# A change to a kernel

A Trainium2 kernel in raw Bass. Each change is traced through the code before it is run; then its result is given, and at the end why.

## The inputs

From the reference program:

~~~python
D_MODEL = 1024
BATCH = 1
SEQ = 512
DEPTH = 1
GROUP_HEADS = 4
HEAD_DIM = 64
GROUP_WIDTH = GROUP_HEADS * HEAD_DIM
N_GROUPS = 4
D_MIX = N_GROUPS * GROUP_WIDTH
IN_SIZES = (GROUP_WIDTH, GROUP_WIDTH, GROUP_WIDTH, GROUP_WIDTH, GROUP_HEADS, GROUP_HEADS, GROUP_WIDTH, GROUP_WIDTH, GROUP_WIDTH, GROUP_WIDTH, GROUP_WIDTH, GROUP_WIDTH, GROUP_WIDTH, GROUP_WIDTH, GROUP_WIDTH, GROUP_WIDTH)
N_IN = sum(IN_SIZES)
MLSTM_F_OFFSET = 4 * GROUP_WIDTH + GROUP_HEADS
MLSTM_CHUNK = 64
HGRN_CHUNK = 64
SCONV_WIDTH = 3
MOBA_BLOCK = 256
MOBA_TOPK = 3
MOBA_QCHUNK = 32
REL_BUCKETS = 32
REL_MAX_DIST = 128
N_MEM = 256
CROSS_HEADS = 4
CROSS_HEAD_DIM = 128
CROSS_WIDTH = CROSS_HEADS * CROSS_HEAD_DIM
D_FF = 2816
FFN_CONV_WIDTH = 3
RMS_EPS = 1e-6
NEG_BIG = -1e30
DEPTH_2 = 2
A_Q_HEADS = 8
A_KV_HEADS = 2
A_GROUP = A_Q_HEADS // A_KV_HEADS
A_WINDOW = 128
A_BLOCK = 128
B_HEADS = 8
GRID_W = 64
NA_KH = 8
NA_KW = 16
RET_HEADS = 8
RET_DK = D_MODEL // RET_HEADS
RET_CHUNK = 128
def setup_inputs(seed=0):
    out = dict(first_inputs(seed))
    for name, value in second_inputs(seed + 1).items():
        if name != "x":
            out[name + "_2"] = value
    return out
def setup_inputs(seed=0):
    import zlib
    import numpy as np
    out = dict(_drawn_inputs(seed))
    spreads = {}
    factors = {'mlstm_norm': 3.037,
     'hgrn_norm': 2.92,
     'ffn_conv_b': 8.0,
     'attn_norm_e_2': 8.0,
     'q_norm_a_2': 8.0,
     'k_norm_a_2': 8.0,
     'sink_a_2': 6.083,
     'q_norm_b_2': 8.0,
     'k_norm_b_2': 8.0,
     'rpb_b_2': 8.0,
     'ret_norm_o_2': 4.645,
     'ret_gn_o_2': 8.0,
     'mlp_norm_2': 3.254}
    for name, (base, spread) in spreads.items():
        noise = np.random.default_rng([zlib.crc32(name.encode()), seed]).standard_normal(out[name].shape)
        drawn = base * np.exp(spread * noise) if base else spread * noise
        out[name] = jnp.asarray(drawn.astype(out[name].dtype))
    for name, factor in factors.items():
        out[name] = (out[name] * factor).astype(out[name].dtype)
    return out
~~~

## The kernel

This version passes the check below. Parts that the changes do not touch are left out, as marked.

~~~python
from contextlib import ExitStack
import numpy as np
import concourse.bass as bass
from concourse import mybir
F32 = mybir.dt.float32
F32R = mybir.dt.float32r
U32 = mybir.dt.uint32
ALU = mybir.AluOpType
ACT = mybir.ActivationFunctionType
AX_X = mybir.AxisListType.X
AX_XY = mybir.AxisListType.XY
P = 128
D = 1024
KT = D // P
N = 512
T = N // P
M = 256
HD = 64
# ... lines 19 to 29 left out
U_EVEN_IN = 18
# ... lines 31 to 49 left out
ODD_HEADS = (range(0, RH // 2 + 1), range(RH // 2 + 1, RH))
# ... lines 51 to 60 left out
for _name, _count in ORDER:
# ... lines 62 to 74 left out
for _name, _w in (("norm_mix_pre", 8), ("norm_mix_post", 8), ("mem_norm", 8), ("norm_cross_pre", 8),
# ... lines 76 to 79 left out
                  ("sink", 8), ("dec_f", 8), ("dec_b", 8), ("gn", 16)):
    PCOL[_name] = _c
# ... lines 82 to 92 stand in the diff
def _constants():
    c = np.zeros((P, CONSTS), np.float32)
    i = np.arange(P)
    def at(name, w):
# ... lines 97 to 107 stand in the diff
    at("tri", P)[:] = np.where(i[None, :] >= i[:, None], 0.0, NEG)
# ... lines 109 to 117 stand in the diff
    q, k = np.arange(P)[:, None], np.arange(3 * P)[None, :]
    rel = k - P - q
# ... lines 120 to 128 left out
def build(nc, x_in, mem_in, w_in, par_in, con_in, moba_in, alibi_in, na_in, dist_in, out):
    with ExitStack() as ctx:
        def sb(name, shape, dt=F32):
            return ctx.enter_context(nc.sbuf_tensor(name, shape, dt))
        def sem(name):
            return ctx.enter_context(nc.semaphore(name))
        gemm_ps = ctx.enter_context(nc.psum_tensor("gemm_ps", [P, 2, N], F32))
        score_ps = ctx.enter_context(nc.psum_tensor("score_ps", [P, 2, N], F32))
        turn_ps = ctx.enter_context(nc.psum_tensor("turn_ps", [P, 2, N], F32))
        out_ps = ctx.enter_context(nc.psum_tensor("out_ps", [P, 2, N], F32))
        x = sb("x", [P, KT, N])
        xh = sb("xh", [P, KT, N], F32R)
        xl = sb("xl", [P, KT, N], F32R)
        raw_at = nc.sbuf_base
        raw = sb("raw", [P, RING, KT * P])
        wl = nc.alloc_sbuf_tensor_at("wl", [P, RING, KT * P], F32R, offset=raw_at)
        wh = sb("wh", [P, RING, KT * P], F32R)
# ... lines 146 to 162 stand in the diff
            return a.rearrange("p (b n) -> p b n", n=N)
        def c_(name, w, p0=0, p1=P):
            return con[p0:p1, CCOL[name]:CCOL[name] + w]
        ident = c_("ident", P)
        ones = c_("ones", P)
# ... lines 168 to 173 left out
        edge = region(28, 4)
        ones_row = arena[:, 42 * N:43 * N]
        conv_padded = arena[:, 24 * N:25 * N + 4]
        values1 = arena[:, 32 * N:34 * N].rearrange("p (t c) -> p t c", c=G)
        mixed = region(34, 2)
        mixed_m = region(41, 2)
        gates = arena[:, 36 * N:37 * N]
        gate_a, gate_b, gate_g = (arena[:, (37 + k) * N:(38 + k) * N] for k in range(3))
        moba_bias = region(20, 4)
        values_moba = arena[:, 4 * N:6 * N].rearrange("p (t c) -> p t c", c=G)
        def gated_scores(h, j):
            base = (arena[:, 28 * N:28 * N + 10 * P], arena[:, 40 * N:40 * N + 10 * P],
# ... lines 186 to 194 left out
        E_AQ, E_AK, E_AV, E_BQ, E_BK, E_BV = 0, 4, 5, 6, 10, 14
        proj2 = region(0, U_EVEN_IN)
# ... lines 197 to 204 left out
        head_in = [region(6 * s, 6) for s in range(2)]
        values_hl = [arena_r[:, a * N:(a + 2) * N].rearrange("p (t c) -> p t c", c=G) for a in (12, 14)]
        decay = arena[:, 16 * N:16 * N + 7 * P]
        ret_qk = (region(18, 2, F32R), region(20, 2, F32R))
        ret_w = [y_r[:, a * N:(a + T) * N].rearrange("p (b n) -> p b n", n=N) for a in (0, T)]
# ... lines 210 to 216 stand in the diff
            return FIRST["in"] + 1 + len(FIRST_BLOCKS) + i
        def ret_unit(h, u=0):
            half = 0 if h in ODD_HEADS[0] else 1
            steps = [p for row in HEAD_STEPS for p in row if p[0] in ODD_HEADS[half]]
            return FIRST[f"odd_in{half}"] + steps.index((h, u))
# ... lines 222 to 226 left out
        def pair_items(kind):
            items = []
            for b in range(2 if kind == "moba" else 4):
                for t in range(T):
# ... lines 231 to 234 left out
                    if kind == "moba":
                        it.update(q=proj1[:, A_Q + b, qs], k=proj1[:, A_K + b, ks], to=4 + b,
                                  bias=[moba_bias[:, 2 * b + s, (3 - t) * P:4 * P] for s in range(2)],
                                  v=[[values_moba[:, c, r] for c in range(lo, hi)] for r in heads])
                    elif kind == "window":
                        it.update(q=proj2[:, E_AQ + b, qs], k=proj2[:, E_AK, ks], to=b,
                                  bias=[alibi[:, 2 * b + s, (lo - t + 1) * P:(hi - t + 1) * P] for s in range(2)],
                                  sink=par[:, PCOL["sink"] + 2 * b:PCOL["sink"] + 2 * b + 2],
                                  v=[[values_a[:, c, s * HD:(s + 1) * HD] for c in range(lo, hi)] for s in range(2)])
                    else:
                        it.update(q=proj2[:, E_BQ + b, qs], k=proj2[:, E_BK + b, ks], to=4 + b, turned=True,
                                  bias=[na_bias[t][:, 2 * b + s, :] for s in range(2)],
# ... lines 247 to 259 left out
        SPREAD_ORDER = (0, 4, 1, 5, 2, 6, 3, 7)
# ... lines 261 to 274 left out
        mem_raw = arena[:, 28 * N:32 * N].rearrange("p (b m) -> p b m", m=M)
        mem_h = arena_r[:, 36 * N:40 * N].rearrange("p (b m) -> p b m", m=M)
        mem_l = arena_r[:, 0:4 * N].rearrange("p (b m) -> p b m", m=M)
        mem_rstd = arena[:, 40 * N:40 * N + M]
        mem_sq = tmp[:, 1, :].rearrange("p (s m) -> p s m", m=M)
# ... lines 280 to 287 stand in the diff
        moba_table_in = sem("moba_table_in")
        memory_in = sem("memory_in")
# ... lines 290 to 293 left out
        unit_split = sem("unit_split")
        unit_done = sem("unit_done")
        emptied = sem("emptied")
# ... lines 297 to 309 left out
        rstd_spread = sem("rstd_spread")
# ... lines 311 to 316 stand in the diff
        bias_added = sem("bias_added")
# ... lines 318 to 364 left out
            def take(s, by=1):
                taken[s] = taken.get(s, 0) + by
                eng.wait_ge(s, taken[s])
            return take, taken
        @block.sync
        def _(sp):
            sp.dma_start(par[:], par_in).then_inc(inputs_in, 16)
            sp.dma_start(x[:, 0, :], x_in[:, 0, :]).then_inc(x_in_sem[0], 16)
            sp.dma_start(x[:, 1, :], x_in[:, 1, :]).then_inc(x_in_sem[1], 16)
            sp.dma_start(con[:, 0:2 * P], con_in[:, 0:2 * P]).then_inc(inputs_in, 16)
            sp.dma_start(raw[:, 0, :], w_in[0:P, :]).then_inc(unit_in[0], 16)
            for b in range(2, KT):
                sp.dma_start(x[:, b, :], x_in[:, b, :]).then_inc(x_in_sem[b], 16)
            for k in range(1, RING):
                sp.dma_start(raw[:, k, :], w_in[k * P:(k + 1) * P, :]).then_inc(unit_in[k], 16)
            sp.dma_start(con[:, 2 * P:], con_in[:, 2 * P:]).then_inc(constants_in, 16)
            with sp.Fori(1, UNITS // RING) as i:
                for k in range(RING):
                    sp.wait_ge(unit_done, RING * i + (k + 1 - RING))
                    sp.dma_start(raw[:, k, :], w_in[bass.ds((RING * i + k) * P, P), :]).then_inc(unit_in[k], 16)
            for n in range(UNITS // RING * RING, UNITS):
                sp.wait_ge(unit_done, n + 1 - RING)
                sp.dma_start(raw[:, n % RING, :], w_in[n * P:(n + 1) * P, :]).then_inc(unit_in[n % RING], 16)
        @block.gpsimd
        def _(pool):
            def lower(k, high):
# ... lines 391 to 393 left out
                m.then_inc(unit_split, 1)
# ... lines 395 to 402 left out
        def _(pe):
# ... lines 404 to 426 left out
            def unit(n, h, l, nkt=KT, width=N):
                pe.wait_ge(unit_split, n + 1)
                if n >= 2:
                    pe.wait_ge(emptied, n - 1)
                products(n, nkt, h, l, width)
            def begun(n, first, end, h, l, o=None):
                pe.wait_ge(unit_split, n + 1)
                if o is None:
                    pe.wait_ge(emptied, n - 1)
# ... lines 436 to 442 left out
            def piece(n, o, first, end, h, l):
                for kt in range(first, end):
                    w = slice(kt * P, (kt + 1) * P)
                    pe.matmul(o, wh[:, n % RING, w], h[:, kt, :], start=(kt == 0), stop=False)
                    pe.matmul(o, wh[:, n % RING, w], l[:, kt, :], start=False, stop=False)
                    m = pe.matmul(o, wl[:, n % RING, w], h[:, kt, :], start=False, stop=(kt == KT - 1))
                if end == KT:
                    m.then_inc(unit_done, 1)
            def units(n0, count, h, l, nkt=KT, width=N, fresh=False, summing=False, summed=0, after=None):
                if fresh:
                    pe.wait_ge(unit_split, n0 + 1)
                    if n0 >= 2:
                        pe.wait_ge(emptied, n0 - 1)
# ... lines 456 to 463 left out
                if rounds:
                    with pe.Fori(0, rounds) as i:
                        for n in range(first, first + RING):
                            pe.wait_ge(unit_split, RING * i + (n + 1))
                            pe.wait_ge(emptied, RING * i + (n - 1))
                            products(n, nkt, h, l, width)
                for n in range(first + RING * rounds, n0 + count):
                    unit(n, h, l, nkt, width)
            def head_stat(b, squares, bank):
# ... lines 473 to 488 stand in the diff
                for kt in range(KT):
# ... lines 490 to 499 left out
                for n in (n0 + 2, n0 + 3):
                    pe.wait_ge(unit_split, n + 1)
                    piece(n, early_bank(n0, n), 0, KT, h, l)
            def next_unit(n, h, l):
                pe.wait_ge(unit_split, n + 1)
                pe.wait_ge(emptied, n - 3)
# ... lines 506 to 510 left out
            def whole_sum():
                take(square_added, KT - 1)
                pe.matmul(turn_ps[:, 0, :], ones, square_sum, start=True, stop=True).then_inc(square_used, 2)
            def token_sums(squares, first, last):
                for c in range(T):
                    col = CCOL["col"] + 4 - c
# ... lines 517 to 528 left out
            def spread_tokens():
                take(token_rstd_ready)
                for c in range(T):
                    m = pe.matmul(spread_rstd[:, c * P:(c + 1) * P], token_rstd[:, c:c + 1].broadcast_to([P, P]),
                                  ident, start=True, stop=True)
# ... lines 534 to 540 left out
            def turn_values(blocks):
                for i, a in enumerate(blocks):
# ... lines 543 to 546 left out
                    m.then_inc(turned_v, 1)
# ... lines 548 to 665 left out
            def turn_attended(b):
                for t in range(T):
                    m = pe.transpose(turn_ps[:, 0, t * P:(t + 1) * P], proj1[:, A_V + b, t * P:(t + 1) * P], ident)
                m.then_inc(turned_v, 1)
# ... lines 670 to 672 left out
            def mlstm():
# ... lines 674 to 696 left out
                pe.wait_ge(emptied, later_unit(FILL_START + 2 * len(FILL_LEVELS)))
                for i in range(2):
                    for t in range(T):
                        m = pe.transpose(gemm_ps[:, i, t * P:(t + 1) * P], proj1[:, M_V + i, t * P:(t + 1) * P], ident)
                    m.then_inc(turned_v, 1)
# ... lines 702 to 712 left out
                        turn_attended(0)
                m.then_inc(weights_used, 1)
                take(copied_v)
# ... lines 716 to 722 stand in the diff
                if i == 1:
                    pe.wait_ge(emptied, later_unit(BESIDE[0]) + 1)
                    take(rows_ready)
# ... lines 726 to 729 left out
                if i == 2:
                    take(spread_used, 2)
# ... lines 732 to 737 stand in the diff
                    pe.wait_ge(emptied, n)
                    products(n, KT, xh, xl, N, bank=0)
                if i == 6:
                    pe.wait_ge(emptied, later_unit(19) + 1)
# ... lines 742 to 752 stand in the diff
                    mix_rows(1, 0, 2)
                    mix_rows(0, 2, 4)
                if i == 10:
                    mix_rows(1, 2, 4)
            def mix_rows(u, first, end):
                n = FIRST["mix"] + u
                if first == 0:
                    pe.wait_ge(unit_split, n + 1)
# ... lines 761 to 773 left out
            def hgrn():
                pe.wait_ge(bias_added, 4)
                for i in range(2):
                    for t in range(T):
                        m = pe.transpose(turn_ps[:, i, t * P:(t + 1) * P], proj1[:, H_I + i, t * P:(t + 1) * P], ident)
                    m.then_inc(turned_v, 1)
# ... lines 780 to 788 left out
                def far(s, ps):
                    q1, q2, q3 = level_kq[1][1], edge[:, 0, :], edge[:, 1, :]
                    r = slice(s * HD, (s + 1) * HD)
                    for j, i, q in ((0, 1, q1), (1, 2, q1), (2, 3, q1), (0, 2, q2), (1, 3, q2), (0, 3, q3)):
                        bank, col = (0, i * P) if j == 0 else (1, (i if j == 1 else 0) * P)
# ... lines 794 to 835 left out
            def retention(h, s):
# ... lines 837 to 875 left out
                elif s == 4:
# ... lines 877 to 879 left out
                    else:
                        pe.matmul(turn_ps[:, 0, :], ones, sq[:, 0, :], start=True, stop=True).then_inc(square_used, 1)
# ... lines 882 to 914 left out
            pe.wait_ge(emptied, FIRST["memory"] + 8)
# ... lines 916 to 919 left out
            for n in range(FIRST["co"] + 1, FIRST["co"] + U_CO):
                pe.wait_ge(unit_split, n + 1)
                pe.wait_ge(emptied, n - 1)
# ... lines 923 to 942 left out
            even, even_out = FIRST["even_in"], FIRST["even_out"]
# ... lines 944 to 950 stand in the diff
            query_stat(1)
            query_stat(2)
# ... lines 953 to 965 stand in the diff
            take(spread_used)
            query_spread(1, score_ps[:, 0, :])
            take(spread_used)
            query_spread(2, score_ps[:, 1, :])
            piece(even + 7, gemm_ps[:, 0, :], 4, KT, xh, xl)
            take(spread_used, 2)
# ... lines 972 to 978 stand in the diff
                    m = pe.transpose(gemm_ps[:, 1, t * P:(t + 1) * P], proj2[:, E_BV + k, t * P:(t + 1) * P], ident)
                m.then_inc(turned_v, 1)
            def prepare_neighbour(i):
# ... lines 982 to 986 left out
                if i in WINDOW_PIECES:
                    u, first, end = WINDOW_PIECES[i]
                    if first == 0:
                        pe.wait_ge(unit_split, even + u + 1)
                        pe.wait_ge(emptied, even + (7 if u == 8 else u))
                        if u > 14:
                            take(copied_v)
                    piece(even + u, gemm_ps[:, 1, :], first, end, xh, xl)
                if i == 0:
                    pe.wait_ge(emptied, even + 8)
                    query_spread(3, gemm_ps[:, 0, :])
# ... lines 998 to 1011 stand in the diff
                    turn_neighbour(3)
                for u, first, end in OUT_PIECES.get(i, []):
                    if first == 0:
                        pe.wait_ge(unit_split, even_out + u + 1)
# ... lines 1016 to 1029 left out
            for u in range(4, KT):
                pe.wait_ge(unit_split, even_out + u + 1)
                pe.wait_ge(emptied, even_out + (u - 3 if u < 6 else u - 1))
# ... lines 1033 to 1047 left out
            for h in range(RH):
                for u in range(U_HEAD):
# ... lines 1050 to 1053 left out
                    if h == RH - 1 and u == U_HEAD - 1:
                        pe.wait_ge(unit_split, last + 1)
                        pe.wait_ge(emptied, last - 1)
# ... lines 1057 to 1087 left out
        def _(act):
# ... lines 1089 to 1158 left out
            def cross_attention(items):
                items0 = taken.get(item_done, 0)
                def exps(i, it):
                    take(logits_ready)
                    for s in range(2):
                        a = 8 * (i % 3) + s
                        m = act.activation(y[:, i % 3, s * M:(s + 1) * M], score_ps[:, i % 2, s * M:(s + 1) * M], ACT.Exp,
                                           bias=small[:, a:a + 1], accum_out=small[:, a + 2:a + 3])
# ... lines 1167 to 1187 left out
            def pair_attention(items, whole=False, between=lambda i: None, wide=False):
                items0 = taken.get(item_done, 0)
                def exps(i, it):
                    take(logits_ready)
                    a = 12 * (i % 3)
                    for s in range(2):
                        if it["sink"] is not None:
                            act.activation(small[:, a + 4 + s:a + 5 + s], it["sink"][:, s:s + 1], ACT.Exp,
                                           bias=small[:, a + s:a + s + 1], scale=-1.0)
# ... lines 1197 to 1228 left out
            def add_bias(n, b):
                key = b in KEY_BLOCKS
                raise_to(n + 3)
                act.wait_ge(emptied, n + 1)
                act.activation(proj1[:, b, :], proj1[:, b, :], ACT.Identity, bias=p_("b_in", b),
                               scale=HD ** -0.5 if key else 1.0).then_inc(bias_added, 1)
# ... lines 1235 to 1238 left out
            def gate_logarithms():
# ... lines 1240 to 1243 left out
                act.activation(gate_b[f, :], gate_a[f, :], ACT.Ln, bias=1.0).then_inc(gate_logs, 1)
            def copy_attended(b):
                take(turned_v)
                act.activation(values_moba[:, :, b * P:(b + 1) * P],
                               turn_ps[:, 0, :].rearrange("p (t c) -> p t c", c=P), ACT.Identity).then_inc(copied_v, 1)
            def exponents(h):
                take(bound_used)
                col = [small[:, 32 + 4 * j + h:33 + 4 * j + h] for j in range(T)]
# ... lines 1252 to 1258 left out
            def mlstm():
# ... lines 1260 to 1269 left out
                act.activation(gate_g[0:4, :], turn_ps[0:4, 1, :], ACT.Abs)
                act.activation(gate_a[0:4, :], turn_ps[32:36, 1, :], ACT.Abs).then_inc(gate_fun, 1)
                for b in range(2):
                    m = act.activation(mixed_m[:, b, :], out_ps[:, b, :], ACT.Identity)
# ... lines 1274 to 1280 stand in the diff
                if i in (0, 2):
                    for b, m in enumerate((mixed, mixed_m)[i // 2][:, b, :] for b in range(2)):
# ... lines 1283 to 1289 stand in the diff
                if i == 7:
                    act.wait_ge(bias_added, len(FIRST_BLOCKS) + 20)
# ... lines 1292 to 1294 left out
                if i in MIXER_SPLITS:
                    first, to = MIXER_SPLITS[i]
                    for b in range(2):
                        take(mixer_ready)
                        act.activation(xh[:, to + b, :], proj1[:, first + b, :], ACT.Copy).then_inc(mixer_high, 1)
            def hgrn():
# ... lines 1301 to 1323 left out
                def level():
# ... lines 1325 to 1340 left out
                act.activation(small[:, 32:48], score_ps[:, 0, 0:16], ACT.Identity).then_inc(cols_ready, 1)
# ... lines 1342 to 1415 left out
            def gated():
                b = 0
                for p in range(len(FF1_PARTS)):
                    for i in range(FF1_PARTS[p]):
# ... lines 1420 to 1423 left out
                        act.activation(sq[:, b % 2, :], tmp[:, b % 2, :], ACT.Silu,
                                       bias=p_("ffn_conv_b", b)).then_inc(hidden_raw, 1)
# ... lines 1426 to 1436 left out
            act.wait_ge(emptied, FIRST["in"] + 1)
# ... lines 1438 to 1469 left out
            def crossed(b):
                raise_to(FIRST["co"] + b // 2 + 3)
                if b < KT - 2:
                    act.wait_ge(emptied, FIRST["co"] + b // 2 + 1)
# ... lines 1474 to 1483 left out
            act.wait_ge(emptied, FIRST["fdown1"] + KT)
# ... lines 1485 to 1495 left out
            even, even_out = FIRST["even_in"], FIRST["even_out"]
            raise_to(even + 3)
            for b in range(5):
                act.wait_ge(emptied, even + b + 1)
                if b >= 2:
                    take(square_used)
# ... lines 1502 to 1510 stand in the diff
                copy_values([values_b[:, :, k * P:(k + 1) * P]], gemm_ps[:, 1:2, :])
            def prepare_neighbour(i):
                if i in WINDOW_TURNS:
                    copy_neighbour(WINDOW_TURNS[i])
                if i < 8:
                    act.wait_ge(emptied, even + 6 + i + 1)
                    if i >= 2:
                        take(square_used)
# ... lines 1519 to 1528 stand in the diff
                    act.activation(xh[:, i - 1, :], y[:, 4 + i, :], ACT.Copy).then_inc(high_made, 1)
                if i == 3:
# ... lines 1531 to 1538 left out
            act.wait_ge(emptied, FIRST["mdown2"] + KT)
# ... lines 1540 to 1543 left out
            act.activation(small[:, 32:48], small[:, 16:32], ACT.Ln, bias=1.0).then_inc(gate_fun, 1)
            make_decay()
            def open_gate(h, u):
                if u >= 4:
                    act.wait_ge(emptied, ret_unit(h, u) + 1)
                    a = head_in[h % 2][:, u, :]
                    act.activation(a, a, ACT.Silu).then_inc(proj_ready, 1)
            for h in range(RH):
                for u in range(U_HEAD):
                    if u < len(HEAD_STEPS[h]):
                        raise_to(ret_unit(*HEAD_STEPS[h][u]) + 3)
                    if u == 4:
                        act.wait_ge(emptied, ret_unit(h, 1) + 1)
                        act.activation(ret_qk[0], head_in[h % 2][:, 0:2, :], ACT.Copy).then_inc(keys_high, 1)
# ... lines 1558 to 1580 left out
        def _(dve):
# ... lines 1582 to 1588 left out
            def done(ins, s=dve_step):
                ins.then_inc(s, 1)
                take(s)
# ... lines 1592 to 1600 left out
            def inverse(a=None):
# ... lines 1602 to 1613 left out
            def scaled(n, dst, s=None, rows=P, width=N, rs=None, factor=1.0, src=None, bank=None, ps=None):
                dve.wait_ge(unit_done, n + 1)
                a = gemm_ps[0:rows, n % 2 if bank is None else bank, 0:width] if ps is None else ps
                r = (rstd if rs is None else rs)[0:rows, 0:width]
# ... lines 1618 to 1626 stand in the diff
                    scaled(later_unit(filled[0]), proj1[:, LATER_BLOCKS[filled[0]], :])
                    filled[0] += 1
            def mixer_out(b):
                out, gain, gate = ((mixed, "hgrn_norm", H_G), (mixed_m, "mlstm_norm", M_O))[b // 2]
                i = b % 2
                bank = (gemm_ps, score_ps)[b // 2][:, i, :]
                take(spread_ready)
                if b < 2:
                    stt(proj1[:, gate + i, :], out[:, i, :], p_(gain, i), bank, ALU.mult, ALU.mult, spread_used)
                    dve.memset(eps[:, 2:3], 0.0).then_inc(mixer_ready, 1)
# ... lines 1637 to 1700 left out
            def pair_attention(items, between=lambda i: None, whole=False, wide=False):
# ... lines 1702 to 1715 left out
                def divide(i, it):
                    take(exp_ready)
                    a = 12 * (i % 3)
                    total, part = small[:, a + 2:a + 4], small[:, a + 8:a + 10]
# ... lines 1720 to 1767 left out
                    m = dve.tensor_tensor(gated_scores(h, j)[:, 0:P], limit_ps[h][:, t], c_("tri", P), ALU.add)
# ... lines 1769 to 1797 left out
            def hgrn():
# ... lines 1799 to 1854 left out
                far_operands(0)
                level_operands(0, 0)
                gate_limits()
                scaled(*first[7])
                dve.wait_ge(constants_in, 16)
                for b in range(2):
# ... lines 1861 to 1867 stand in the diff
                                diagonal(s), mask.unsqueeze(1).broadcast_to([P, T, P]),
                                score_ps[:, s, :].rearrange("p (j c) -> p j c", c=P)), scores_used)
                    for lev, half in enumerate(LEVELS):
                        ahead = b == 0 and lev == 0
# ... lines 1872 to 1887 left out
                        fill()
                    scores(7)
                diagonal_limits(0)
                diagonal_limits(1)
                take(weights_used)
            def decay_argument(h):
                done(dve.tensor_scalar(decay, dist[:, 0:7 * P], small[:, 48 + h:49 + h], None, ALU.mult))
                stt(decay, dist[:, 7 * P:14 * P], small[:, 56 + h:57 + h], decay, ALU.mult, ALU.add, gate_arg)
# ... lines 1896 to 1966 left out
            def gated():
# ... lines 1968 to 1981 left out
                    if p:
                        store(FIRST[f"fdown{p - 1}"], p == 1)
# ... lines 1984 to 1989 stand in the diff
            dve.wait_ge(inputs_in, 32)
            for b in KEY_BLOCKS:
                done(dve.tensor_scalar(p_("b_in", b), p_("b_in", b), HD ** -0.5, None, ALU.mult))
# ... lines 1993 to 2001 left out
            def split_mixer(first, to):
                for b in range(2):
                    take(mixer_high)
# ... lines 2005 to 2010 stand in the diff
                if i == 1:
                    for b in range(2):
                        take(spread_ready)
                        done(dve.tensor_tensor(mixed_m[:, b, :], mixed_m[:, b, :], gemm_ps[:, b, :], ALU.mult),
                             spread_used)
# ... lines 2016 to 2022 stand in the diff
                    dve.memset(eps[:, 2:3], 0.0).then_inc(mixer_ready, 1)
                    dve.wait_ge(bias_added, len(FIRST_BLOCKS) + 18)
# ... lines 2025 to 2083 left out
            even, even_out = FIRST["even_in"], FIRST["even_out"]
# ... lines 2085 to 2097 left out
            done(dve.tensor_scalar(sinks, sinks, -1.0, None, ALU.mult))
            for name in ("ka", "kb"):
# ... lines 2100 to 2106 stand in the diff
            head_scaled(E_AQ + 1, "qa", score_ps[:, 0, :])
            head_scaled(E_AQ + 2, "qa", score_ps[:, 1, :])
            project(7)
            dve.wait_ge(layer_tables_in, 16 * 20)
            def prepare_neighbour(i):
                if i in WINDOW_PIECES and WINDOW_PIECES[i][2] == KT:
                    project(WINDOW_PIECES[i][0], 1)
# ... lines 2114 to 2122 stand in the diff
                if i == 2:
                    project(17, 1)
# ... lines 2125 to 2174 left out
def _stream(inp):
# ... lines 2176 to 2184 left out
    memory = _blocks(np.concatenate([inp["w_ck"][0], inp["w_cv"][0]], 1))
# ... lines 2186 to 2188 left out
    def parts(sizes, ups, down):
        at = np.concatenate([[0], np.cumsum(sizes)])
# ... lines 2191 to 2200 left out
    pair = np.array([0, 4, 1, 5, 2, 6, 3, 7])
# ... lines 2202 to 2208 left out
    for half in range(2):
# ... lines 2210 to 2253 left out
def _na_bias(rpb):
    q = np.arange(P)
    out = []
    for t, lo, hi in ((0, 0, 2), (1, 0, 3), (3, 2, 4)):
# ... lines 2258 to 2261 left out
        col = np.clip(kc[None] - qc[:, None] + 15, 0, 30)
        row = kr[None] - qr[:, None] + 7
# ... lines 2264 to 2289 left out
~~~

## The check

Each version is built for the chip and then run in the instruction-level simulator with its race detector on. The run must end, and the outputs must be finite and agree with the reference within bounds. A version can fail by a data race, a semaphore race, a deadlock, NaN or inf, wrong values, a read of memory that it has not written, or a refusal by the build. The simulator fills memory that was never written with NaN and refuses most reads of bytes that still belong to an earlier tile.

## Change 1, to the kernel above

~~~diff
--- before.py
+++ after.py
@@ -82,11 +82,12 @@
     _c += _w
 PARAMS = _c
 NSTAT = 16
+HEAD_ROWS = 32
 LEVELS = (64, 32, 16, 8, 4, 2, 1)
 CCOL = {}
 _c = 0
-for _name, _w in (("ident", P), ("ones", P), ("stat", NSTAT + P), ("pair", 8 * P), ("row", 4 * P),
-                  ("col", 16), ("tri", P), ("level", 8 * P), ("half", 16)):
+for _name, _w in (("ident", P), ("ones", P), ("stat", NSTAT + 2), ("pair", 8 * P), ("row", 4 * P),
+                  ("col", 16), ("tri", P), ("level", 7 * P), ("half", 16)):
     CCOL[_name] = _c
     _c += _w
 CONSTS = _c
@@ -97,11 +98,12 @@
         return c[:, CCOL[name]:CCOL[name] + w]
     at("ident", P)[:] = np.eye(P)
     at("ones", P)[:] = 1.0
-    at("stat", NSTAT + P)[:HD, NSTAT] = 1.0
-    at("stat", NSTAT + P)[HD:, NSTAT + 1] = 1.0
+    at("stat", NSTAT + 2)[:HD, NSTAT] = 1.0
+    at("stat", NSTAT + 2)[HD:, NSTAT + 1] = 1.0
     for b in range(8):
-        at("pair", 8 * P)[2 * b, b * P:b * P + HD] = 1.0
-        at("pair", 8 * P)[2 * b + 1, b * P + HD:(b + 1) * P] = 1.0
+        for part in (0, HEAD_ROWS):
+            at("pair", 8 * P)[part + 2 * b, b * P:b * P + HD] = 1.0
+            at("pair", 8 * P)[part + 2 * b + 1, b * P + HD:(b + 1) * P] = 1.0
     for h in range(4):
         at("row", 4 * P)[h, h * P:(h + 1) * P] = 1.0
     at("col", 16)[:, 4] = 1.0
@@ -109,9 +111,8 @@
     for n, half in enumerate(LEVELS):
         seg = i // (2 * half)
         right = (i % (2 * half)) >= half
-        at("level", 8 * P)[:, n * P:(n + 1) * P] = (
+        at("level", 7 * P)[:, n * P:(n + 1) * P] = (
             (seg[:, None] == seg[None, :]) & ~right[:, None] & right[None, :])
-    at("level", 8 * P)[:, 7 * P:] = np.eye(P)
     at("half", 16)[:HD, 0] = at("half", 16)[HD:, 1] = HD ** -0.5
     return c
 def _alibi():
@@ -146,17 +147,20 @@
         y_at = nc.sbuf_base
         y_all = sb("y_all", [P, (KT + 1) * N])
         y = y_all[:, :].rearrange("p (b n) -> p b n", n=N)
-        y_r = nc.alloc_sbuf_tensor_at("y_r", [P, KT * N], F32R, offset=y_at)
+        y_r = nc.alloc_sbuf_tensor_at("y_r", [P, (KT + 1) * N], F32R, offset=y_at)
         sq = sb("sq", [P, 2, N])
         rstd = sb("rstd", [P, N])
         tmp = sb("tmp", [P, 2, N])
         ARENA = 43 * N
         arena_at = nc.sbuf_base
         arena = sb("arena", [P, ARENA])
+        con_at = nc.sbuf_base
         con = sb("con", [P, CONSTS])
+        con_r = nc.alloc_sbuf_tensor_at("con_r", [P, CONSTS], F32R, offset=con_at)
         small = sb("small", [P, 64])
         eps = sb("eps", [P, 12])
         par = sb("par", [P, PARAMS])
+        head_columns = sb("head_columns", [P, T * HEAD_ROWS])
         arena_r = nc.alloc_sbuf_tensor_at("arena_r", [P, ARENA], F32R, offset=arena_at)
         def region(first, blocks, dt=F32):
             a = (arena if dt is F32 else arena_r)[:, first * N:(first + blocks) * N]
@@ -210,7 +214,7 @@
         dist = arena[:, 22 * N:22 * N + 14 * P]
         rstd_r = arena[:, 42 * N:43 * N]
         ret_h, ret_l = region(26, 8, F32R), region(34, 8, F32R)
-        mh, ml = y_r[:, :].rearrange("p (b n) -> p b n", n=N), region(32, 8, F32R)
+        mh, ml = y_r[:, 0:KT * N].rearrange("p (b n) -> p b n", n=N), region(32, 8, F32R)
         hidden = [(region(16 * s, 8, F32R), region(16 * s + 8, 8, F32R)) for s in range(2)]
         padded = [arena[:, 32 * N + s * (N + 4):32 * N + (s + 1) * (N + 4)] for s in range(2)]
         def later_unit(i):
@@ -280,8 +284,14 @@
         square_sum = tmp[:, 0, :]
         token_std, token_rstd = eps[:, 4:8], eps[:, 8:12]
         spread_rstd = turn_ps[:, 1, :]
-        HEAD_COLS = 2 * T
-        query_std, mixer_std, neighbour_std = y[:, 4, 0:5 * 8], y[:, 8, 0:4 * 8], y[:, 8, 0:8 * 8]
+        def head_sums(bank, blocks):
+            return bank[:, 0:T * NSTAT].rearrange("p (c h) -> p c h", c=T)[:, :, 0:2 * blocks]
+        def head_inverse(blocks):
+            return head_columns[:, :].rearrange("p (c h) -> p c h", c=T)[:, :, 0:2 * blocks]
+        def head_rows(b):
+            return y_r[:, b * N:(b + 1) * N]
+        MIXER_ROWS, QUERY_ROWS, NEIGHBOUR_ROWS = 6, 5, 8
+        ALL_SPREADS = 2 + 4 + 5 + 8
         inputs_in = sem("inputs_in")
         constants_in = sem("constants_in")
         x_in_sem = [sem(f"x_in_{b}") for b in range(KT)]
@@ -311,6 +321,9 @@
         half_crossed = sem("half_crossed")
         spread_read = sem("spread_read")
         rows_ready = sem("rows_ready")
+        head_columns_ready = sem("head_columns_ready")
+        head_columns_turned = sem("head_columns_turned")
+        head_rows_high = sem("head_rows_high")
         spread_ready = sem("spread_ready")
         spread_used = sem("spread_used")
         turned_v = sem("turned_v")
@@ -473,16 +486,19 @@
                 take(square_ready)
                 w = CCOL["stat"] + NSTAT
                 for c in range(T):
-                    a = b * HEAD_COLS + 2 * c
+                    a = c * NSTAT + 2 * b
                     m = pe.matmul(bank[:, a:a + 2], squares[:, c * P:(c + 1) * P], con[:, w:w + 2], start=True, stop=True)
                 m.then_inc(square_used, 1)
-            def head_spread(b, inverse, bank):
+            def turn_head_columns(bank):
+                take(head_columns_ready)
                 for c in range(T):
-                    for s in range(2):
-                        a = b * HEAD_COLS + 2 * c + s
-                        m = pe.matmul(bank[s * HD:(s + 1) * HD, c * P:(c + 1) * P],
-                                      inverse[:, a:a + 1].broadcast_to([P, HD]), ident, start=True, stop=True)
-                m.then_inc(spread_ready, 1)
+                    m = pe.transpose(bank[0:HEAD_ROWS, c * P:(c + 1) * P],
+                                     head_columns[:, c * HEAD_ROWS:(c + 1) * HEAD_ROWS], ident)
+                m.then_inc(head_columns_turned, 1)
+            def head_spread(b, rows, bank):
+                w = CCOL["pair"] + b * P
+                pe.matmul(bank, con_r[0:2 * HEAD_ROWS, w:w + P], head_rows(rows)[0:2 * HEAD_ROWS, :],
+                          start=True, stop=True).then_inc(spread_ready, 1)
             def early_units(n0, h, l):
                 pe.wait_ge(unit_split, n0 + 2)
                 pe.wait_ge(emptied, n0)
@@ -716,7 +732,7 @@
                 turn_attended(1)
             def spread_one(b, rows):
                 w = CCOL["pair"] + b * P
-                pe.matmul(gemm_ps[:, b % 2, :], con[:, w:w + P], rows, start=True, stop=True).then_inc(spread_ready, 1)
+                pe.matmul(gemm_ps[:, b % 2, :], con[0:HEAD_ROWS, w:w + P], rows[0:HEAD_ROWS, :], start=True, stop=True).then_inc(spread_ready, 1)
             def mixer_stat(b):
                 head_stat(b, y[:, 6 + b % 2, :], gemm_ps[:, 1, :])
             def finish_mixers(i):
@@ -732,6 +748,8 @@
                 if i in (2, 3):
                     for b in (2 * (i - 2), 2 * (i - 2) + 1):
                         mixer_stat(b)
+                if i == 5:
+                    turn_head_columns(gemm_ps[:, 1, :])
                 if i in BESIDE:
                     n = later_unit(BESIDE[i])
                     pe.wait_ge(unit_split, n + 1)
@@ -742,11 +760,11 @@
                     take(rows_ready)
                 if i == 6:
                     for b in range(2):
-                        head_spread(b, mixer_std, gemm_ps[:, b % 2, :])
+                        head_spread(b, MIXER_ROWS, gemm_ps[:, b % 2, :])
                 if i == 8:
                     pe.wait_ge(scores_used, taken[scores_used] + 1)
                     for b in (2, 3):
-                        head_spread(b, mixer_std, score_ps[:, b % 2, :])
+                        head_spread(b, MIXER_ROWS, score_ps[:, b % 2, :])
                     take(spread_used, 2)
                     mix_rows(0, 0, 2)
                 if i == 9:
@@ -944,7 +962,7 @@
             def query_stat(b):
                 head_stat(b, sq[:, b % 2, :], turn_ps[:, 0, :])
             def query_spread(b, bank):
-                head_spread(b, query_std, bank)
+                head_spread(b, QUERY_ROWS, bank)
             early_units(even, xh, xl)
             query_stat(0)
             next_unit(even + 4, xh, xl)
@@ -953,13 +971,17 @@
             next_unit(even + 5, xh, xl)
             query_stat(3)
             query_stat(4)
-            unit(even + 6, xh, xl)
+            pe.wait_ge(unit_split, even + 7)
+            pe.wait_ge(emptied, even + 5)
+            piece(even + 6, gemm_ps[:, 1, :], 0, 5, xh, xl)
+            turn_head_columns(turn_ps[:, 1, :])
+            for t in range(T):
+                m = pe.transpose(turn_ps[:, 0, t * P:(t + 1) * P], proj2[:, E_AV, t * P:(t + 1) * P], ident)
+            m.then_inc(turned_v, 1)
+            piece(even + 6, gemm_ps[:, 1, :], 5, KT, xh, xl)
             take(rows_ready)
             query_spread(4, score_ps[:, 0, :])
             query_spread(0, score_ps[:, 1, :])
-            for t in range(T):
-                m = pe.transpose(turn_ps[:, 0, t * P:(t + 1) * P], proj2[:, E_AV, t * P:(t + 1) * P], ident)
-            m.then_inc(turned_v, 1)
             pe.wait_ge(unit_split, even + 8)
             pe.wait_ge(emptied, even + 6)
             piece(even + 7, gemm_ps[:, 0, :], 0, 4, xh, xl)
@@ -972,7 +994,7 @@
             def neighbour_stat(b):
                 head_stat(b, y[:, 7 + b % 2, :], gemm_ps[:, 0, :])
             def neighbour_spread(b):
-                head_spread(b, neighbour_std, gemm_ps[:, 0, :])
+                head_spread(b, NEIGHBOUR_ROWS, gemm_ps[:, 0, :])
             def turn_neighbour(k):
                 pe.wait_ge(emptied, even + 15 + k)
                 for t in range(T):
@@ -998,14 +1020,18 @@
                 if i in WINDOW_TURNS:
                     turn_neighbour(WINDOW_TURNS[i])
                 if i == 10:
+                    turn_head_columns(gemm_ps[:, 0, :])
+                if i == 11:
                     take(rows_ready)
-                if 10 < i <= 18:
+                if 11 < i <= 18:
                     take(spread_used)
-                if 10 <= i <= 17:
-                    neighbour_spread(SPREAD_ORDER[i - 10])
+                if 11 <= i <= 18:
+                    neighbour_spread(SPREAD_ORDER[i - 11])
             pair_attention(pair_items("window"), prepare_neighbour)
             outputs0 = taken[group_used]
             def window_part(i):
+                if i == 1:
+                    take(spread_used)
                 if i in LAST_PIECES:
                     piece(even + 17, gemm_ps[:, 1, :], *LAST_PIECES[i], xh, xl)
                 if i == 3:
@@ -1274,7 +1300,13 @@
                 m.then_inc(recurrence_copied, 1)
                 copy_attended(1)
                 act.dma_start(arena[:, 28 * N:32 * N], mem_in).then_inc(memory_in, 16)
+            def high_rows(rows, bank):
+                take(head_columns_turned)
+                act.activation(head_rows(rows)[0:HEAD_ROWS, :], bank[0:HEAD_ROWS, :],
+                               ACT.Copy).then_inc(head_rows_high, 1)
             def finish_mixers(i):
+                if i == 5:
+                    high_rows(MIXER_ROWS, gemm_ps[:, 1, :])
                 if i == 2:
                     take(square_used, 2)
                     act.wait_ge(spread_used, 2)
@@ -1283,7 +1315,7 @@
                         act.activation(y[:, 6 + b, :], m, ACT.Square).then_inc(square_ready, 1)
                 if i == 4:
                     take(square_used, 2)
-                    act.activation(mixer_std, gemm_ps[:, 1, 0:4 * HEAD_COLS], ACT.Sqrt, bias=eps[:, 0:1],
+                    act.activation(head_inverse(4), head_sums(gemm_ps[:, 1, :], 4), ACT.Sqrt, bias=eps[:, 0:1],
                                    scale=1.0 / HD).then_inc(std_ready, 1)
                 if i in BESIDE:
                     add_bias(later_unit(BESIDE[i]), LATER_BLOCKS[BESIDE[i]])
@@ -1502,9 +1534,10 @@
                 act.activation(sq[:, b % 2, :], proj2[:, E_AQ + b, :], ACT.Square).then_inc(square_ready, 1)
                 raise_to(even + 4 + b)
             take(square_used, 2)
-            act.activation(query_std, turn_ps[:, 0, 0:5 * HEAD_COLS], ACT.Sqrt, bias=eps[:, 0:1],
+            act.activation(head_inverse(5), head_sums(turn_ps[:, 0, :], 5), ACT.Sqrt, bias=eps[:, 0:1],
                            scale=1.0 / HD).then_inc(std_ready, 1)
             raise_to(even + 9)
+            high_rows(QUERY_ROWS, turn_ps[:, 1, :])
             copy_values([values_a])
             raise_to(even + 10)
             def copy_neighbour(k):
@@ -1519,10 +1552,14 @@
                     act.activation(y[:, 7 + i % 2, :], proj2[:, E_BQ + i, :], ACT.Square).then_inc(square_ready, 1)
                 if i == 9:
                     take(square_used, 2)
-                    act.activation(neighbour_std, gemm_ps[:, 0, 0:8 * HEAD_COLS], ACT.Sqrt, bias=eps[:, 0:1],
+                    act.activation(head_inverse(8), head_sums(gemm_ps[:, 0, :], 8), ACT.Sqrt, bias=eps[:, 0:1],
                                    scale=1.0 / HD).then_inc(std_ready, 1)
+                if i == 10:
+                    high_rows(NEIGHBOUR_ROWS, gemm_ps[:, 0, :])
                 if i in WINDOW_RAISES:
                     raise_to(even + WINDOW_RAISES[i])
+                if i == 18:
+                    act.wait_ge(spread_ready, ALL_SPREADS)
             pair_attention(pair_items("window"), whole=True, between=prepare_neighbour)
             def window_part(i):
                 if 1 <= i <= 4:
@@ -1618,9 +1655,14 @@
                 if src is not None:
                     a, r = src(a), src(r)
                 stt(dst, a, factor, r, ALU.mult, ALU.mult, emptied)
-            def head_rows(rows):
+            def invert_heads(blocks):
                 take(std_ready)
-                done(dve.reciprocal(rows, rows), rows_ready)
+                done(dve.reciprocal(head_inverse(blocks), head_inverse(blocks)), head_columns_ready)
+            def low_rows(rows, bank):
+                take(head_rows_high)
+                r = head_rows(rows)
+                done(dve.tensor_tensor(r[HEAD_ROWS:2 * HEAD_ROWS, :], bank[0:HEAD_ROWS, :],
+                                       r[0:HEAD_ROWS, :].bitcast(F32), ALU.subtract), rows_ready)
             filled = [0]
             def fill(count=1):
                 for _ in range(count):
@@ -1861,7 +1903,8 @@
                     if not b:
                         fill(FILL_START)
                     def scores(lev):
-                        mask = con[:, CCOL["level"] + lev * P:CCOL["level"] + (lev + 1) * P].bitcast(U32)
+                        a = CCOL["level"] + lev * P if lev < len(LEVELS) else CCOL["ident"]
+                        mask = con[:, a:a + P].bitcast(U32)
                         for s in range(2):
                             take(scores_ready)
                             done(dve.copy_predicated(
@@ -1984,6 +2027,7 @@
                 store(FIRST["fdown2"], False, squared=True)
             dve.memset(eps[:, 0:1], RMS_EPS)
             dve.memset(eps[:, 1:2], GN_EPS)
+            done(dve.memset(head_columns[:, :], 0.0))
             for w in (gate_a, gate_b):
                 done(dve.memset(w, 0.0))
             done(dve.memset(ones_row, 1.0))
@@ -2005,6 +2049,8 @@
                     done(dve.tensor_tensor(xl[:, to + b, :], proj1[:, first + b, :], xh[:, to + b, :].bitcast(F32),
                                            ALU.subtract), rhs_ready)
             def finish_mixers(i):
+                if i == 5:
+                    low_rows(MIXER_ROWS, gemm_ps[:, 1, :])
                 if i in BESIDE:
                     n = BESIDE[i]
                     scaled(later_unit(n), proj1[:, LATER_BLOCKS[n], :], bank=0)
@@ -2016,7 +2062,7 @@
                     dve.wait_ge(bias_added, len(FIRST_BLOCKS) + 15)
                     short_conv(0)
                 if i == 4:
-                    head_rows(mixer_std)
+                    invert_heads(4)
                     take(outputs_open)
                     for b in range(2):
                         done(dve.tensor_tensor(mixed[:, b, :], mixed[:, b, :], proj1[:, H_G + b, :], ALU.mult))
@@ -2100,7 +2146,8 @@
                 done(dve.tensor_scalar(p_(name, 0), p_(name, 0), HD ** -0.5, None, ALU.mult))
             for u in range(2, 6):
                 project(u)
-            head_rows(query_std)
+            invert_heads(5)
+            low_rows(QUERY_ROWS, turn_ps[:, 1, :])
             head_scaled(E_AK, "ka", score_ps[:, 0, :])
             head_scaled(E_AQ, "qa", score_ps[:, 1, :])
             project(6)
@@ -2114,9 +2161,11 @@
                 if i == 0:
                     head_scaled(E_AQ + 3, "qa", gemm_ps[:, 0, :])
                 if i == 9:
-                    head_rows(neighbour_std)
-                if 10 <= i <= 17:
-                    b = SPREAD_ORDER[i - 10]
+                    invert_heads(8)
+                if i == 10:
+                    low_rows(NEIGHBOUR_ROWS, gemm_ps[:, 0, :])
+                if 11 <= i <= 18:
+                    b = SPREAD_ORDER[i - 11]
                     head_scaled(E_BQ + b, "qb" if b < 4 else "kb", gemm_ps[:, 0, :])
             pair_attention(pair_items("window"), prepare_neighbour, whole=True)
             def split_window(i):
~~~

### Trace

1. Hunks in order.
- Constants: "stat" is NSTAT+2 wide, "level" 7·P, "pair" gains ones at rows 32+2b and 33+2b.
- Buffers: y_r grows to 9 blocks; con_r aliases con as F32R; head_columns is [128, 128]; mh is sliced to 8 blocks.
- Helpers: head_sums, head_inverse, head_rows; row blocks 6, 5, 8; ALL_SPREADS = 19. Three semaphores are added.
- PE: head_stat column is c·16+2b; turn_head_columns is new; head_spread is one F32R matmul; spread_one is cut to 32 rows.
- Mixer: transpose at i 5 in gemm bank 1. Query: unit even+6 split round a transpose in turn_ps bank 1. Neighbour: transpose at i 10, spreads moved to 11..18, a take moved to window_part 1.
- ACT: high_rows, strided Sqrt, a wait at i 18. DVE: invert_heads, low_rows, mask 7 from "ident", memset of head_columns.

2. Layout. For c=3, b=7 the stat goes to columns 62..63; head_sums views [P,4,16] over 64 columns and takes 0:2·blocks. The Sqrt output `head_inverse(4)` is [P,4,8] of [P,4,32]. Shapes agree. Each transpose takes [128,32] to [32,128], four filling 512 columns of one bank.

3. Are transposed columns past 2·blocks written? `done(dve.memset(head_columns[:, :], 0.0))` covers them. Query and neighbour passes leave at worst finite old values, which meet zeros in "pair" outside rows 2b, 2b+1 and their +32 copies. The memset reaches PE through invert_heads, a later DVE instruction whose head_columns_ready PE waits for. No NaN arises here.

4. Spread operands. `con_r[0:2 * HEAD_ROWS, w:w + P]` is K=64, M=128; the moving operand is [64,512], both starting at partition 0. Rows 0:32 come from ACT's Copy into F32R, rows 32:64 from the DVE subtraction. Their sum is high plus low, once each, so the value matches the old spread to near fp32.

5. Who writes con_r? No line writes under that name; the bytes come from the con DMA as F32. The values used are 0 and 1, exact in any rounding, and the second con transfer has constants_in, as before for "pair". Would a builder check demand a rounded producer for an F32R operand? The Trainium skill does not say; a risk remains, without a printed line that makes it a refusal.

6. low_rows legality. in0 is PSUM partitions 0:32, in1 SBUF 0:32, out SBUF 32:64. Only one input is PSUM, as the Trainium skill's PSUM page requires of VectorE. Only one input is SBUF, so the two-SBUF-inputs quadrant hazard has no subject. Output is a 4-byte dtype in SBUF.

7. Mixer chain. The last stats go at PE i 3; ACT i 4 takes square_used 2 and reads bank 1; DVE i 4 inverts and raises head_columns_ready. PE i 5 then overwrites bank 1, so the stats have been read. ACT i 5 waits head_columns_turned, DVE i 5 waits head_rows_high, and their reads of bank 1 are ordered. PE i 6 takes rows_ready before writing banks 0 and 1. BESIDE products stay on bank 0.

8. Mixer rows sit in y block 6, where `y[:, 6 + b % 2, :]` held squares. ACT overwrites it at i 5 after taking both square_used at i 4, so the stat reads are done. Whether a left-out line uses block 6 up to i 8 is not printed.

9. Can the chain deadlock? PE at i needs DVE at i-1 and ACT/DVE at i need PE at i: 5 needs 4, then 6 needs 5; likewise 10 and 11. The old neighbour chain already had PE at 10 waiting DVE at 9, and DVE at 9 waiting ACT at 9. The lag is no shorter.

10. Query chain. The removed `unit(even + 6)` waited unit_split even+7 and emptied even+5; both are written out again. Bank: even+7 uses bank 0, so even+6 uses bank 1 by parity. piece 0..5 starts the group, piece 5..8 stops it and raises unit_done once. The transposes between go to turn_ps, not bank 1 of gemm_ps, so no zero region is shared.

11. PE blocks mid-unit on head_columns_ready. DVE reaches invert_heads after project(2..5), all already issued by PE; Sqrt needs five stats, also issued. ACT then runs raise_to(even+9) before high_rows: could that need even+6 done? With RING likely at least 4, unit even+9 needs at most even+5 done. No cycle.

12. turn_ps bank 1: any earlier read there is over, as DVE has passed project(5) when PE proceeds. Bank 0 gets the value transposes only after ACT's Sqrt read it, through std_ready and head_columns_ready. PE's next wait, rows_ready, follows low_rows.

13. Query rows in y block 5: last read is spread 3 at i 0. DVE consumes it at i 0 through head_scaled. Window outputs, which ACT reads at `y[:, 4 + i, :]` for i 1..4, are in blocks 5..8; that group 0 fills block 5 only after its four items is an inference, since the writer is left out.

14. Neighbour: squares use blocks 7 and 8; ACT takes the last square_used at 9 and overwrites block 8 at 10. Spreads 11..18 are eight. PE takes spread_used at 12..18, seven, plus `if i == 1` in window_part, making eight. Balanced.

15. Does between reach 18? The eight-item moba loop has PE work at i 10, which is n+2; with 16 items n+2 is 18. ACT and DVE loop ends are left out, but both get matching i 18 lines.

16. Block 8 after spread 18: ACT waits `spread_ready, ALL_SPREADS`. The count 2+4+5+8 = 19 matches spread_one twice, mixer 4, query 5, neighbour 8. DVE at 18 takes the same spread in head_scaled.

17. Masks and space. scores(7) reads "ident", an identity as the dropped eighth level was. con loses 254 columns and head_columns adds 128, so SBUF falls. spread_one keeps the nonzero rows 0..15 and drops the new copies at 32, so it does not double.

18. Weighing. No printed line gives a fault. The riskiest access is block 8, closed by the ALL_SPREADS wait and DVE's take; the remaining doubts are the F32R view of con and left-out uses of y blocks. The forecast is that the version passes.

Verdict before the run: it passes the check (chance of passing: 66 in 100).

### Result

The version read memory that it had not written, or went out of bounds.

~~~text
RuntimeError: Attempt to read data for sbuf tensor con_r_51 (id: 19) accessed memory that's potentially conflicting with
  - con (line 133, 
~~~

## Trying a fix

The message refuses a read through `con_r_51` because its bytes potentially conflict with `con`, whose entry names line 133; the text is cut after that. Both tensors start at `con_at`. The sync queue fills the constants only through `con`, and no line writes `con_r`. The change's `head_spread` is the reader: it takes `con_r[0:2 * HEAD_ROWS, w:w + P]`. Step 5 saw that no write bears the name, but looked for trouble in rounding. `y_r` does not share the slip, since `high_rows` and `low_rows` write the rows through it. The repair needs an F32R write of "pair" after `constants_in` and before `rows_ready`. An in-place Vector copy supplies it without a further buffer. `spread_one` would then meet the reverse conflict through `con`, so it must read `con_r` as F32.

~~~diff
--- before.py
+++ after.py
@@ -733,5 +733,5 @@
             def spread_one(b, rows):
                 w = CCOL["pair"] + b * P
-                pe.matmul(gemm_ps[:, b % 2, :], con[0:HEAD_ROWS, w:w + P], rows[0:HEAD_ROWS, :], start=True, stop=True).then_inc(spread_ready, 1)
+                pe.matmul(gemm_ps[:, b % 2, :], con_r[0:HEAD_ROWS, w:w + P].bitcast(F32), rows[0:HEAD_ROWS, :], start=True, stop=True).then_inc(spread_ready, 1)
             def mixer_stat(b):
                 head_stat(b, y[:, 6 + b % 2, :], gemm_ps[:, 1, :])
@@ -1900,4 +1900,6 @@
                 scaled(*first[7])
                 dve.wait_ge(constants_in, 16)
+                done(dve.tensor_scalar(con_r[:, CCOL["pair"]:CCOL["pair"] + 8 * P],
+                                       con[:, CCOL["pair"]:CCOL["pair"] + 8 * P], 1.0, None, ALU.mult))
                 for b in range(2):
                     if not b:
~~~

The copy gives all of "pair" an F32R writer, keeps its zeros and ones exact, and `done` waits for it. The later `rows_ready` takes carry it to the matmuls, provided `hgrn` runs before the mixers finish, as the fills suggest. No memory or semaphore is added. Risks are a left-out read of "pair" through `con`, and faults in the new neighbour or `y` block chains that the first refusal hid. A pass is somewhat more likely than not. Chance of passing: 66 in 100.

The patched version passed the check.

The run confirms that an F32R write through `con_r` ends the refusal and that no other fault shows in the check; the patched version was not run on a chip. The patch ends the refused read and gives up no part of the change. The copy writes back the zeros and ones that the DMA had already put there, so the spreads compute the same values: the patch only quiets the check. It adds one Vector instruction with its wait. The `spread_one` hunk was not tested alone. The forecast's order, `hgrn` before the mixers finish, rests on left-out lines.

## Why change 1 failed

The deciding rule comes from the check's statement, which refuses most reads of bytes that still belong to an earlier tile: for most reads, bytes must be last written under the name that reads them. Before the change, `head_spread` read `ident` through `con` and the inverses through `y`, with no second name on the constants.

On a chip this alone would probably do no harm (not run). `con_at` is taken from `nc.sbuf_base` directly before `con` is allocated, so both names should cover the same bytes, and the "pair" columns that `head_spread` reads hold only 0 and 1.

The trace in hindsight. Step 5 reached the place and closed it wrongly. It tested whether 0 and 1 survive rounding, whether the second con transfer has `constants_in` and whether a builder check demands a rounded producer. It assumed that bytes present at the address suffice, so its own finding, "No line writes under that name", was already the failure.

Step 5 also closed with "without a printed line that makes it a refusal", which is false, since the check's statement is such a line. Step 18 repeated the doubt as a minor remainder, and its "No printed line gives a fault" and its naming of block 8 as the riskiest access were false for the same reason.

The recounts hold: 254 columns dropped in step 17, and 19 spreads in step 16. Step 11's lower bound on `RING` is an inference, since its value is not printed; the failure does not depend on it. The patched version passed with the block 8 wait and the three transpose chains as the change wrote them.

To carry over. When a change adds a second tensor name over an existing SBUF address, find a write through that very name before its first read; for most reads a DMA through the old name does not count in this check, even when the values are identical. Then look at the reads through the old name that come after a write through the new one, since the same rule applies to them on the bytes written.
